# A change to a kernel

A Trainium2 kernel in Tile. Each change is traced through the code before it is run; then its result is given, and at the end why.

## The inputs

From the reference program:

~~~python
D_MODEL = 1024
BATCH = 1
SEQ = 2048
DEPTH = 1
RET_HEADS = 4
RET_DK = 128
RET_DV = 256
RET_CHUNK = 128
ROPE_BASE = 10000.0
ATT_HEADS = 8
ATT_DH = 64
DILATED_PATTERNS = ((128, 1), (512, 4), (2048, 16))
NUM_BUCKETS = 32
MAX_DISTANCE = 1024
N_GROUPS = 4
EXPERTS_PER_GROUP = 4
N_EXPERTS = N_GROUPS * EXPERTS_PER_GROUP
TOP_K = 2
D_EXPERT = 512
MOE_BLOCK = 128
DEEPNORM_ALPHA = (2.0 * DEPTH) ** 0.25
DEEPNORM_BETA = (8.0 * DEPTH) ** -0.25
LN_EPS = 1e-5
NEG_INF = -1e30
RET_QK_W = RET_HEADS * RET_DK
RET_V_W = RET_HEADS * RET_DV
ATT_W = ATT_HEADS * ATT_DH
IN_SPLITS = (RET_QK_W, RET_QK_W, RET_V_W, RET_V_W, ATT_W, ATT_W, ATT_W, D_MODEL, D_MODEL)
IN_OFFSETS = tuple(int(v) for v in np.cumsum((0,) + IN_SPLITS))
IN_COLS = IN_OFFSETS[-1]
SPLIT_POINTS = list(IN_OFFSETS[1:-1])
kernel_name = 'hybrid_retention_dilated_hmoe_block'
~~~

The reference program's inputs, by name, type and shape:

~~~text
x: float32 [1, 2048, 1024]
w_in: float32 [1, 1024, 6656]
ret_decay_fwd: float32 [1, 4]
ret_decay_bwd: float32 [1, 4]
ret_gn_g: float32 [1, 1024]
w_proj_ret: float32 [1, 1024, 1024]
rel_bias: float32 [32, 8]
w_proj_attn: float32 [1, 512, 1024]
w_out: float32 [1, 1024, 1024]
ln1_g: float32 [1, 1024]
ln1_b: float32 [1, 1024]
router_w_group: float32 [1, 1024, 4]
router_b_group: float32 [1, 4]
router_w_expert: float32 [1, 1024, 16]
router_b_expert: float32 [1, 16]
w_gate: float32 [1, 16, 1024, 512]
w_up: float32 [1, 16, 1024, 512]
w_down: float32 [1, 16, 512, 1024]
ln2_g: float32 [1, 1024]
ln2_b: float32 [1, 1024]
~~~

## The kernel

This version passes the check below. Parts that the changes do not touch are left out, as marked.

~~~python
import math
from contextlib import ExitStack
import numpy as np
import concourse.bass as bass
import concourse.bacc as bacc
import concourse.tile as tile
from concourse import mybir
from concourse.bass_utils import run_bass_kernel_spmd
F32 = mybir.dt.float32
F32R = mybir.dt.float32r
BF16 = mybir.dt.bfloat16
I32 = mybir.dt.int32
AF = mybir.ActivationFunctionType
OP = mybir.AluOpType
AX = mybir.AxisListType
T, D = 2048, 1024
NT = T // 128
RH, DK, DV = 4, 128, 256
AH, DH = 8, 64
NB = 32
NE, FE = 16, 512
ALPHA = 2.0 ** 0.25
EPS = 1e-5
BIG = 1e30
EV = 3
PATTERNS = ((128, 1), (512, 4), (2048, 16))
QA, KA, VA, GR, GA = 3072, 3584, 4096, 4608, 5632
QR, KR, VR, SG = 0, 512, 1024, 2048
class Ring:
    def __init__(self, views):
        self.views = views
        self.i = 0
    def next(self):
        v = self.views[self.i % len(self.views)]
        self.i += 1
        return v
class Region:
    def __init__(self, g, name, side="left"):
        self.name, self.n = name, 0
        self.guard = g.tc.tile_pool(name=name, bufs=1, side=side, reuse_waits="tile")
        self.pool = self.guard.__enter__()
    def t(self, elems, dt=F32):
        self.n += 1
        return self.pool.tile([128, elems], dt, name=f"{self.name}_{self.n}")[:]
    def ring(self, elems, n, dt=F32):
        return Ring([self.t(elems, dt) for _ in range(n)])
    def close(self):
        self.guard.__exit__(None, None, None)
def ap3(src, off, dims):
    return bass.AP(tensor=src.tensor, offset=src.offset + off, ap=[list(d) for d in dims])
class K:
    pass
def split(nc, hi, lo, src):
    nc.scalar.activation(hi, src, AF.Copy)
    nc.vector.tensor_sub(lo, src, hi)
class H:
    def __init__(self, g):
        self.g = g
        self.xs, self.slot = {}, {i: i for i in range(4)}
        self.left = Region(g, "h")
        self.add_x(self.left, 0, 1)
        w = lambda: self.left.t(1024, F32R).rearrange("p (k c) -> p k c", k=2)
        self.wr = Ring([(w(), w()) for _ in range(5)])
        self.raw = self.left.ring(1024, 2)
        self.rt, self.tmp = self.left.ring(384, 2), self.left.t(512)
        self.xT = g.xT.rearrange("k p t -> p k t")
        self.w_in = g.w_in.rearrange("(k p) c -> p k c", p=128)
    def add_x(self, region, *slots):
        for i in slots:
            self.xs[i] = [region.t(4096, F32R).rearrange("p (k t) -> p k t", k=8) for _ in range(2)]
    def tok_tiles(self):
        self.e = Region(self.g, "he")
        self.ev = self.e.ring(1024, EV)
    def qk_tiles(self):
        self.e = Region(self.g, "hq")
        self.e1, self.e8 = self.e.ring(512, 3), self.e.ring(2048, 2)
    def load_x(self, gi, slot, parts=range(4)):
        nc = self.g.nc
        hi, lo = self.xs[slot]
        self.slot[gi] = slot
        for k in range(2 * parts[0], 2 * parts[-1] + 2, 2):
            raw = self.raw.next().rearrange("p (k c) -> p k c", k=2)
            nc.sync.dma_start(raw, self.xT[:, k:k + 2, gi * 512:(gi + 1) * 512])
            split(nc, hi[:, k:k + 2, :], lo[:, k:k + 2, :], raw)
    def load_w(self, off, parts=range(4)):
        nc, res = self.g.nc, []
        for k2 in parts:
            hi, lo = self.wr.next()
            raw = self.raw.next().rearrange("p (k c) -> p k c", k=2)
            nc.sync.dma_start(raw, self.w_in[:, 2 * k2:2 * k2 + 2, off:off + 512])
            split(nc, hi, lo, raw)
            res.append((hi, lo))
        return res
    def prod_tok(self, ps, w, t):
        xh, xl = self.xs[self.slot[t // 4]]
        c = slice((t % 4) * 128, (t % 4) * 128 + 128)
        for k in range(8):
            hi, lo = w[k // 2]
            for n, (s, m) in enumerate(((xh, hi), (xh, lo), (xl, hi))):
                self.g.nc.tensor.matmul(ps, s[:, k, c], m[:, k % 2, :], start=k + n == 0, stop=k * 3 + n == 23)
            if k in (2, 5):
                yield
        yield
    def prod_first(self, w, gi):
        xh, xl = self.xs[self.slot[gi]]
        ps = [self.g.bank() for _ in range(4)]
        for k2, (hi, lo) in enumerate(w):
            for t in range(4):
                c = slice(t * 128, t * 128 + 128)
                for k in (2 * k2, 2 * k2 + 1):
                    for n, (s, m) in enumerate(((xh, hi), (xh, lo), (xl, hi))):
                        self.g.nc.tensor.matmul(ps[t], s[:, k, c], m[:, k % 2, :], start=k + n == 0, stop=k * 3 + n == 23)
        return {4 * gi + t: ps[t] for t in range(4)}
    def prod_t(self, ps, w, m, gi):
        xh, xl = self.xs[self.slot[gi]]
        c = slice(m * 128, m * 128 + 128)
        for k in range(8):
            hi, lo = w[k // 2]
            for n, (s, x) in enumerate(((hi, xh), (lo, xh), (hi, xl))):
                self.g.nc.tensor.matmul(ps, s[:, k % 2, c], x[:, k, :], start=k + n == 0, stop=k * 3 + n == 23)
            if k in (2, 5):
                yield
        yield
    def qk_att(self, kind, w):
# ... lines 125 to 128 left out
        def parts(hi, lo, src):
            nc.scalar.activation(hi, src, AF.Copy, scale=sc)
            nc.vector.scalar_tensor_tensor(lo, src, sc, hi, op0=OP.mult, op1=OP.subtract)
        for m in range(4):
            rows = slice(m * 128, (m + 1) * 128)
            hi, lo = self.e8.next(), self.e8.next()
            for gi in range(4):
                ps = g.bank()
                yield from self.prod_t(ps, w, m, gi)
                if q:
                    for p, d4 in ((0, 1), (1, 4)):
# ... lines 140 to 143 left out
                        for i, t in enumerate((h2, l2)):
                            nc.sync.dma_start(v(g.d_q[p, i, rows, :])[:, :, n * gi:n * gi + n], v(t))
                s = slice(32 * gi, 32 * gi + 32)
                v = lambda t: t.rearrange("p (r n) -> p r n", r=16)
                parts(v(hi.bitcast(F32R))[:, :, s], v(lo.bitcast(F32R))[:, :, s], ps.rearrange("p (n r) -> p r n", r=16))
            for i, t in enumerate((hi, lo)):
                nc.sync.dma_start((g.d_q[2, i] if q else g.d_k[i])[rows, :], t)
        self.e.close()
    def tokens(self, kind, dst, c0, w, groups, done={}):
        g, nc = self.g, self.g.nc
        for t2 in (2 * gi + i for gi in groups for i in range(2)):
            e = self.ev.next()
            if kind in ("qr", "kr"):
# ... lines 157 to 159 left out
            for tt in range(2):
# ... lines 161 to 165 left out
                if kind in ("qr", "kr"):
# ... lines 167 to 175 left out
                    nc.gpsimd.tensor_tensor(es, es, self.tmp, op=OP.add)
                elif tt:
                    nc.scalar.activation(es, ps, AF.Copy)
                else:
# ... lines 180 to 182 left out
def stream_h1(g, h):
    right = Region(g, "hx", "right")
    h.add_x(right, 2, 3)
    h.tok_tiles()
    few, start, w = h.raw, Region(g, "start"), []
    h.raw = Ring(few.views + start.ring(1024, 2).views)
    for k in range(4):
# ... lines 190 to 195 left out
    yield from h.tokens("va", g.d_va, 0, w, (2, 3), h.prod_first(w, 2))
    bt = Region(g, "bias")
    tmp = bt.ring(1160, 2)
    phase_bias(g, tmp)
# ... lines 200 to 203 left out
    yield from h.qk_att("ka", h.load_w(KA))
    right.close()
def stream_h2(g, h):
    h.tok_tiles()
    cols = [("qr", g.d_qr, 0, QR), ("kr", g.d_kr, 0, KR)]
    for d, off in ((g.d_vr, VR), (g.d_g, SG), (g.d_gr, GR), (g.d_ga, GA)):
        cols += [("", d, 0, off), ("", d, 512, off + 512)]
    for groups in ((2, 3), (0, 1)):
        for kind, dst, c0, off in cols:
            w = h.load_w(off)
            for i, gi in enumerate(groups):
                yield from h.tokens(kind, dst, c0, w, (gi,))
                if gi >= 2 and off == cols[-1][3]:
                    h.load_x(i, i)
def phase_bias(g, ev):
# ... lines 219 to 227 left out
    for p in range(3):
        nc.gpsimd.dma_start(ap3(g.d_toep, p * 8 * 128 * 385, [[128 * 385, 8], [385, 128], [1, 384]]),
                          f3[:8, p, None, :].to_broadcast([8, 128, 384]))
def att_tiles():
    for i in range(16):
        a, b = max(8 * i - 4, 0), min(8 * i + 12, 128)
        yield 0, 128 * i, 128 * i, 1, (0, 1, 16, a, b - a, a - (8 * i - 4))
    for r in range(4):
        for j in range(4):
            a, b = max(32 * j - 16, 0), min(32 * j + 48, 128)
            yield 1, 512 * r + 128 * j, 512 * j + r, 4, (r, 4, 4, a, b - a, a - (32 * j - 16))
    for r in range(16):
        yield 2, 128 * r, r, 16, (r, 1, 1, 0, 128, 0)
def stream_att(g, h):
    nc, mem = g.nc, Region(g, "at", "right")
    KH, KL, Q = ([mem.t(2048, F32R) for _ in range(2)] for _ in range(3))
    bias = mem.t(1280).rearrange("p (h k) -> p h k", h=2)
# ... lines 245 to 247 left out
    def load(hp, p, j, n=512):
        c = slice(512 * j, 512 * j + n)
        for i in range(2):
            o = (128 * hp + 64 * i) * T + 512 * j
            if p == 0:
                for l, t in enumerate((KH[i], KL[i])):
                    nc.gpsimd.dma_start(t[:, c], ap3(g.d_k, l * 512 * T + o, [[0, 2], [T, 64], [1, n]]))
            nc.gpsimd.dma_start(Q[i][:, c], ap3(g.d_q, 2 * p * 512 * T + o, [[512 * T, 2], [T, 64], [1, n]]))
        if j == 0:
            w = 128 if p == 2 else 256
            nc.sync.dma_start(bias[:, :, 256 * p:256 * p + w],
                              ap3(g.d_toep, (p * 8 + 2 * hp) * 128 * 385 + (191 if p == 2 else 127),
                                  [[384, 128], [128 * 385, 2], [1, w]]))
    def scores(st):
# ... lines 262 to 265 left out
        for c in range(nch):
            src = ap3(g.d_va, (16 * n0 + r0 + c * rs * nr // 2) * 512 + 128 * hp,
                      [[rs * 512, nr // nch], [16 * 512, nn], [1, 128]][nr == 1:])
            nc.sync.dma_start(v[:cw, c, :], src)
        ot = st["ot"] = orr.next()
        wn = (16, 64, 128)[p]
        def keys(t):
            w = t.rearrange("p (r n) -> p r n", r=16)
            return w[:, r0:r0 + rs * (nr - 1) + 1:rs, n0:n0 + nn]
# ... lines 275 to 280 left out
        for e in range(2):
            pe = pr.next()[:, :nr * nn]
            st["pe"].append(pe)
            bv = bias[:, e, 256 * p:256 * p + nr * wn].rearrange("p (n r) -> p r n", n=wn)[:, :, drop:drop + nn]
            nc.vector.tensor_tensor_reduce(out=r3(pe), in0=r3(ps[:, e, :nr * nn]), in1=bv, scale=1.0, scalar=3e38,
# ... lines 286 to 288 left out
    def transposes(st):
        nch, cw = st["nch"], st["cw"]
        pts = g.bank("att").rearrange("p (h c q) -> p h c q", h=2, c=2)
        pt = st["pt"] = ptr.next().rearrange("p (h c q) -> p h c q", h=2, c=2)
        for e in range(2):
            for c in range(nch):
                nc.tensor.transpose(pts[:cw, e, c, :], st["pe"][e][:, c * cw:(c + 1) * cw], ident)
        (nc.vector.tensor_copy if st["j"] % 2 == 0 else nc.scalar.copy)(pt[:cw, :, :nch, :], pts[:cw, :, :nch, :])
    def values(st):
        hp, p, q0, row0, rstep, _ = st["unit"]
        nch, cw, pt, v, ot = st["nch"], st["cw"], st["pt"], st["v"], st["ot"]
        po = g.bank("att")
        for e in range(2):
            for c in range(nch):
                nc.tensor.matmul(po[:, 64 * e:64 * e + 64], pt[:cw, e, c, :], v[:cw, c, 64 * e:64 * e + 64],
                                 start=c == 0, stop=c == nch - 1)
        nc.vector.tensor_copy(ot[:, :128], po[:, :128])
        nc.sync.dma_start(ap3(g.d_o, ((4 * p + hp) * T + row0) * 132, [[rstep * 132, 128], [1, 132]]), ot)
    units = [{"unit": (hp,) + t} for hp in range(4) for t in att_tiles()]
    n = len(units)
# ... lines 309 to 311 left out
    for j in range(n + 2):
        if j < n:
            units[j]["j"] = j
            scores(units[j])
            if j % 4 == 3 and j + 16 - j % 16 < n:
                load(*units[j + 16 - j % 16]["unit"][:2], j % 16 // 4)
            yield
            if j % 48 == 47 and j + 1 < n:
                for _ in range(4):
                    yield
            if j >= 48 + 6 and j % 48 in (6, 14, 22, 30):
                combine.load(j // 48 - 1, (j % 48 - 6) // 8)
            if j >= 48 + 6 and j % 48 in (10, 18, 26, 34):
                combine.store()
        if j % 5 == 0 and j // 5 < 35:
            r, dst = 128 * (j // 5), g.d_y
            if r >= 2 * T + 256:
                r, dst = T, g.d_x1
# ... lines 330 to 337 left out
    mem.close()
    g.wp = Region(g, "wp", "right")
    pairs = [load_proj(g, g.wp, k, h.raw.next()) for k in PROJ[:5]]
    r1 = stream_r1(g)
# ... lines 342 to 349 left out
class Combine:
    def __init__(self, g):
        self.g = g
        self.c = g.comb_c
        self.s = g.comb.ring(64, 2)
    def load(self, hp, i):
        nc, g, st = self.g.nc, self.g, self.s.next()
        c = self.c.rearrange("p (a b c) -> p a b c", a=3, b=4)
        for p in range(3):
            nc.sync.dma_start(c[:, p], ap3(g.d_o, ((4 * p + hp) * T + 512 * i) * 132, [[132, 128], [128 * 132, 4], [1, 132]]))
        m, s = (st[:, 8 * i:8 * i + 8].rearrange("p (b e) -> p b e", b=4) for i in range(2))
        w = st[:, 16:40].rearrange("p (a b e) -> p a b e", a=3, b=4)
# ... lines 362 to 379 left out
    def store(self):
        nc, g, (hp, i) = self.g.nc, self.g, self.at
        c = self.c.rearrange("p (a b c) -> p a b c", a=3, b=4)
        ps, t = g.bank("att"), self.c[:, 528:1040]
        for b in range(4):
            nc.tensor.transpose(ps[:, 128 * b:128 * b + 128], c[:, 0, b, :128], g.ident)
        nc.vector.tensor_copy(t, ps)
        nc.sync.dma_start(ap3(g.d_at, 4 * i * 128 * 512 + 128 * hp, [[512, 128], [128 * 512, 4], [1, 128]]),
                          t.rearrange("p (b q) -> p b q", b=4))
def decay_tables(g, t):
    nc = g.nc
    raw = t[:, 0:8]
    for d, src in enumerate((g.ret_decay_fwd, g.ret_decay_bwd)):
        nc.sync.dma_start(raw[:, 4 * d:4 * d + 4], ap3(src, 0, [[0, 128], [1, 4]]))
    col = t[:, 8:16]
    nc.sync.dma_start(col[:, :5], g.poscol)
# ... lines 396 to 422 left out
def heads(t, d):
    return t.rearrange("p (h d) -> p h d", d=d)
def stream_r1(g):
    nc, mem = g.nc, Region(g, "r1", "right")
    kr, br, vr, sr = mem.ring(512, 2), mem.ring(512, 2), mem.ring(1024, 2), mem.ring(1024, 3)
    zb, cd = g.zx[:, 8:12], g.zx[:, 20:24]
    S = sr.next()
    nc.vector.memset(S, 0.0)
    nc.sync.dma_start(g.d_sb[NT - 1], S)
    for n in range(NT - 1, 0, -1):
# ... lines 433 to 449 left out
        S = S2
        nc.sync.dma_start(g.d_sb[n - 1], S)
    mem.close()
PROJ = list(range(8, 12)) + list(range(8))
def passes(a, w):
    return ((a[0], w[0]), (a[0], w[1]), (a[1], w[0]))
def load_proj(g, mem, k, raw, pair=None):
    pair = pair or [mem.t(1024, F32R) for _ in range(2)]
    g.nc.sync.dma_start(raw, g.w_proj[k])
    split(g.nc, *pair, raw)
    return pair
def stream_m1(g):
    nc, left, right = g.nc, Region(g, "m1l"), Region(g, "m1r", "right")
    ring = left.ring
    qr, kr, vr, gr, sbr = ring(512, 2), ring(512, 2), ring(1024, 2), ring(1024, 2), ring(1024, 1)
    fr, tr, mr, sfr = ring(512, 3), ring(512, 3), ring(512, 1), ring(1024, 2)
    yr, u1, gn, smr = ring(1024, 1), ring(1024, 1), left.t(1024), ring(64, 2)
    g.wpair.update({k: [right.t(1024, F32R) for _ in range(2)] for k in PROJ[5:]})
    ring = right.ring
    gtr, atr, ath, atl = ring(2048, 1), ring(512, 2), ring(512, 1, F32R), ring(512, 1, F32R)
    oth, otl = ring(1024, 2, F32R), ring(1024, 2, F32R)
# ... lines 471 to 476 left out
    def ret_load(n):
        rows = slice(128 * n, 128 * n + 128)
        q, k, v, gg = qr.next(), kr.next(), vr.next(), gr.next()
        for t, d in ((q, g.d_qr), (k, g.d_kr), (v, g.d_vr), (gg, g.d_g)):
            nc.sync.dma_start(t, d[rows, :])
        return q, k, v, gg
    def back_load(n):
        state["sb"] = sbr.next()
        nc.sync.dma_start(state["sb"], g.d_sb[n])
    def ret(n):
# ... lines 487 to 491 left out
        S = state["S"]
# ... lines 493 to 498 left out
        T = []
        for h in range(4):
# ... lines 501 to 504 left out
            t = tr.next()
            T.append(t)
            nc.scalar.copy(t, ps)
            yield
# ... lines 509 to 557 left out
    def proj_load(n):
        rows = slice(128 * n, 128 * n + 128)
        ar, gt = atr.next(), gtr.next()
        nc.sync.dma_start(ar, g.d_at[n])
        nc.sync.dma_start(gt[:, :1024], g.d_ga[rows, :])
        nc.sync.dma_start(gt[:, 1024:], g.d_gr[rows, :])
        return ar, gt
    def proj(n):
# ... lines 566 to 570 left out
        for part in range(2):
            x = (ah, al) if part == 0 else (oh, ol)
            ks = range(8, 12) if part == 0 else range(8)
            for j in range(2):
                c = slice(512 * j, 512 * j + 512)
                ps = g.bank()
                for k in ks:
                    kk = 128 * (k - ks[0])
                    for i, (a, w) in enumerate(passes(x, g.wpair[k])):
                        nc.tensor.matmul(ps, a[:, kk:kk + 128], w[:, c], start=k == ks[0] and i == 0,
                                         stop=k == ks[-1] and i == 2)
                    if k % 2:
                        yield
# ... lines 584 to 602 left out
    for k in PROJ[5:]:
        load_proj(g, None, k, raw.next(), g.wpair[k])
    nc.sync.dma_start(gn, ap3(g.ret_gn_g, 0, [[0, 128], [1, 1024]]))
    for n in range(NT):
        if n:
# ... lines 608 to 616 left out
    left.close()
    g.m2w = Region(g, "m2w")
    g.pairs = [[g.m2w.t(2048, F32R) for _ in range(2)] for _ in range(4)]
    g.wout = [[t[:, 1024 * i:1024 * i + 1024] for t in p] for p in g.pairs for i in range(2)]
# ... lines 621 to 626 left out
    for _ in proj(NT - 1):
        pass
    right.close()
    g.wp.close()
    g.comb.close()
# ... lines 632 to 645 left out
class Router:
    def __init__(self, g, mem):
# ... lines 648 to 651 left out
        self.tri, self.one, self.acc = mem.t(128, BF16), mem.t(128, BF16), mem.t(20, BF16)
# ... lines 653 to 655 left out
        nc.sync.dma_start(self.w, g.router_w)
        nc.sync.dma_start(self.b, ap3(g.router_b, 0, [[0, 128], [1, 20]]))
        nc.sync.dma_start(self.c, g.routecst)
        nc.sync.dma_start(tri, g.tri)
# ... lines 660 to 662 left out
        nc.vector.memset(self.acc, 0.0)
        nc.sync.dma_start(empty[:, :1024], ap3(g.empty, 0, [[0, 128], [1, 1024]]))
        nc.sync.dma_start(empty[:, 1024:], g.gempty)
        nc.sync.dma_start(g.d_slot.rearrange("(p c) o -> p (c o)", p=128), empty[:, :1024])
        nc.sync.dma_start(g.d_gslot.rearrange("(p c) o -> p (c o)", p=128), empty[:, 1024:])
        self.last = []
    def route(self, n0, B, L):
# ... lines 670 to 672 left out
        def new(*d):
            n = int(np.prod(d)) * B
            v = t[:, o[0]:o[0] + n]
            o[0] += n
            names = " ".join("abc"[:len(d)])
            return v.rearrange(f"p (n {names}) -> p n {names}", n=B, **{"abc"[i]: d[i] for i in range(len(d))}) if d else v
        def wide(v, *d):
            return v.to_broadcast([128, B, *d])
        i4, i4m, eb = self.c[:, 0:4], self.c[:, 4:8], self.c[:, 8:28]
        G, E = L[:, :, 0:4], L[:, :, 4:20].rearrange("p n (a b) -> p n a b", a=4)
        def first_max(v, m, oh):
            nc.vector.tensor_reduce(m, v, axis=AX.X, op=OP.max)
            nc.vector.tensor_tensor(oh, v, wide(m[:, :, None], 4), op=OP.is_equal)
            nc.vector.scalar_tensor_tensor(oh, oh, -8.0, wide(i4[:, None, :], 4), op0=OP.mult, op1=OP.add)
            k = new()
            nc.vector.tensor_reduce(k, oh, axis=AX.X, op=OP.min)
            nc.vector.tensor_tensor(oh, wide(i4m[:, None, :], 4), wide(k[:, :, None], 4), op=OP.is_equal)
# ... lines 690 to 701 left out
        nc.vector.tensor_sub(x, v2, v1)
        nc.scalar.activation(x, x, AF.Exp)
        w = self.tok[:, n0:n0 + B, :, 2].bitcast(F32)
        nc.vector.scalar_tensor_tensor(gw, x, 1.0, gw, op0=OP.add, op1=OP.mult)
        nc.vector.reciprocal(gm, gw)
        nc.vector.tensor_copy(w[:, :, 0], gm)
        nc.vector.tensor_mul(w[:, :, 1], gm, x)
        for O, oh in ((O1, oh1), (O2, oh2)):
            nc.vector.tensor_tensor(O, wide(goh[:, :, :, None], 4, 4), wide(oh[:, :, None, :], 4, 4), op=OP.mult)
        Os = new(10).bitcast(BF16)
        flat = lambda v: v.rearrange("p n a b -> p n (a b)")
        nc.vector.tensor_add(Os[:, :, :16], flat(O1), flat(O2))
        nc.vector.tensor_copy(Os[:, :, 16:], goh)
        def finish():
            ps = g.bank("att")
            for b in range(B):
                r = ps[:, 20 * b:20 * b + 20]
                nc.tensor.matmul(r, self.one, self.acc, start=True, stop=False)
                for bb in range(b):
                    nc.tensor.matmul(r, self.one, Os[:, bb, :], start=False, stop=False)
                nc.tensor.matmul(r, self.tri, Os[:, b, :], start=False, stop=True)
            nc.vector.tensor_tensor(rk, ps[:, :20 * B].rearrange("p (n e) -> p n e", n=B), wide(eb[:, None, :], 20),
                                    op=OP.add)
            for b in range(B):
                nc.vector.tensor_add(self.acc, self.acc, Os[:, b, :])
            sl = g.slot.rearrange("p (n c) -> p n c", c=3)[:, n0:n0 + B]
            for c, (O, r) in enumerate(((flat(O1), rk[:, :, :16]), (flat(O2), rk[:, :, :16]), (goh, rk[:, :, 16:]))):
                nc.vector.tensor_mul(O, O, r)
                s = new()
                nc.vector.tensor_reduce(s, O, axis=AX.X, op=OP.add)
                nc.vector.tensor_copy(sl[:, :, c], s)
            for c in range(3):
                for b in range(B):
                    i = nc.gpsimd.indirect_dma_start(
                        out=g.d_gslot if c == 2 else g.d_slot,
                        out_offset=bass.IndirectOffsetOnAxis(ap=sl[:, b, c:c + 1], axis=0),
                        in_=self.tok[:, n0 + b, 0, 0:1] if c == 2 else self.tok[:, n0 + b, c, :], in_offset=None)
                    for p in self.last:
                        g.tc.declare_no_dep(i.ins, p.ins, reason="other slots")
                    self.last.append(i)
        return finish
    def counts(self):
        g = self.g
        nc, t = g.nc, self.tmp.next()
        ps = g.bank("att")
        nc.tensor.matmul(ps[:, :20], self.one, self.acc, start=True, stop=True)
        c, m, b = t[:, 0:20], t[:, 20:340].rearrange("p (e j) -> p e j", e=20), t[:, 340:360]
        nc.vector.tensor_copy(c, ps[:, :20])
        nc.vector.tensor_tensor(m, c[:, :, None].to_broadcast([128, 20, 16]),
                                self.c[:, None, 28:44].to_broadcast([128, 20, 16]), op=OP.is_gt)
        nc.vector.tensor_reduce(b, m, axis=AX.X, op=OP.add)
        nc.vector.tensor_copy(g.cnt[:, :20], c)
        nc.vector.tensor_copy(g.cnt[:, 20:], b)
def stream_m2(g):
    nc, mem = g.nc, Region(g, "m2", "right")
    mr, mh, ml = mem.ring(1024, 2), mem.ring(1024, 2, F32R), mem.ring(1024, 2, F32R)
    xr, zr, tr = mem.ring(1024, 2), mem.ring(1024, 4), mem.ring(1024, 2)
    gain, shift = mem.t(1024), mem.t(1024)
    sr, lr = mem.ring(16, 2), mem.ring(80, 2)
    for t, d in ((gain, g.ln1_g), (shift, g.ln1_b)):
        nc.sync.dma_start(t, ap3(d, 0, [[0, 128], [1, 1024]]))
    R = Router(g, mem)
    st, ready = {}, {}
    def load(n):
        m, h, l, x = mr.next(), mh.next(), ml.next(), xr.next()
        nc.sync.dma_start(m, g.d_m[n])
        nc.sync.dma_start(x, g.x[128 * n:128 * n + 128, :])
        split(nc, h, l, m)
        ready[n] = h, l, x
    def mix(n):
        h, l, x = ready.pop(n)
        z = zr.next()
        if n + 1 < NT:
            load(n + 1)
        for j in range(2):
            c = slice(512 * j, 512 * j + 512)
            ps = g.bank()
            for k in range(8):
                kk = slice(128 * k, 128 * k + 128)
                for i, (a, w) in enumerate(passes((h, l), g.wout[k])):
                    nc.tensor.matmul(ps, a[:, kk], w[:, c], start=k + i == 0, stop=k * 3 + i == 23)
                if k % 2:
                    yield
            nc.vector.scalar_tensor_tensor(z[:, c], x[:, c], ALPHA, ps, op0=OP.mult, op1=OP.add)
        layer_norm(g, z, sr.next(), gain, shift)
        nc.sync.dma_start(g.d_x1[128 * n:128 * n + 128, :], z)
        st[n] = z
    sizes = [4, 4, 4, 3, 1]
    starts = {sum(sizes[:i]): b for i, b in enumerate(sizes)}
    cur = {}
    def logits(n):
        z, t = st.pop(n), tr.next()
        for j in range(2):
            ps = g.bank("att")
            for i in range(4):
                k = 4 * j + i
                nc.tensor.transpose(ps[:, 128 * i:128 * i + 128], z[:, 128 * k:128 * k + 128], g.ident)
            nc.scalar.copy(t[:, 512 * j:512 * j + 512], ps)
            yield
        if n in starts:
            cur.update(n0=n, B=starts[n], L=lr.next())
        L = cur["L"][:, :20 * cur["B"]].rearrange("p (n c) -> p n c", c=20)
        ps = g.bank("att")
        for k in range(8):
            nc.tensor.matmul(ps[:, :20], t[:, 128 * k:128 * k + 128], R.w[:, k, :], start=k == 0, stop=k == 7)
        nc.vector.tensor_add(L[:, n - cur["n0"], :], ps[:, :20], R.b)
        yield
        if n == cur["n0"] + cur["B"] - 1:
            cur["finish"] = R.route(cur["n0"], cur["B"], L)
    load(0)
    g.moe = MoE(g)
    for n in range(NT + 2):
        finish = cur.pop("finish", None)
        weave(mix(n) if n < NT else iter(()), logits(n - 2) if n > 1 else iter(()), 0.4)
        if finish:
            finish()
    cur.pop("finish")()
    R.counts()
    mem.close()
class MoE:
    def __init__(self, g):
        self.g, self.mem = g, Region(g, "mw")
        t, v8 = self.mem.t, lambda v: v.rearrange("p (k c) -> p k c", k=8)
        gu = [[t(2048, F32R) for _ in range(2)]] + g.pairs
        self.gur = Ring([[v8(v) for v in p] for p in gu])
        self.dnr = Ring([[t(1024, F32R) for _ in range(2)] for _ in range(4)])
        self.raw = self.mem.ring(1024, 3)
        self.wg, self.wd = {(0, 0): self.load_gu(0, 0)}, {(0, k): self.load_dn(0, k) for k in range(4)}
    def load_gu(self, e, m):
        nc, p = self.g.nc, self.gur.next()
        for j in range(2):
            r, c = self.raw.next().rearrange("p (k c) -> p k c", k=4), slice(4 * j, 4 * j + 4)
            nc.sync.dma_start(r, self.g.w_gu[e, m, :, c, :])
            split(nc, p[0][:, c], p[1][:, c], r)
        return p
    def load_dn(self, e, k):
        nc, p, r = self.g.nc, self.dnr.next(), self.raw.next()
        nc.sync.dma_start(r, self.g.w_dn[e, k])
        split(nc, *p, r)
        return p
    def gather(self, dst, src, idx):
        return self.g.nc.gpsimd.indirect_dma_start(out=dst, out_offset=None, in_=src,
                                                   in_offset=bass.IndirectOffsetOnAxis(ap=idx, axis=0))
    def scatter(self, dst, idx, src):
        return self.g.nc.gpsimd.indirect_dma_start(out=dst, out_offset=bass.IndirectOffsetOnAxis(ap=idx, axis=0),
                                                   in_=src, in_offset=None)
    def tiles(self):
        g, t = self.g, self.mem2.t
        def part(k, n):
            return t(k * n, F32R).rearrange("p (k t) -> p k t", k=k)
        self.dnr.views.insert(self.dnr.i % 4, [t(1024, F32R) for _ in range(2)])
        self.dnr.i %= 4
        self.x, self.h, self.o = ([part(k, n), part(k, n)] for k, n in ((8, 256), (4, 256), (8, 128)))
        self.xg, self.yr = self.mem2.ring(1024, 2), self.mem2.ring(1024, 2)
        self.sr, self.hr = self.mem2.ring(256, 2), self.mem2.ring(256, 2)
        self.ir = Ring([t(12, I32).rearrange("p (b c) -> p b c", c=4) for _ in range(4)])
        self.il = t(4, I32).rearrange("p (b c) -> p b c", c=4)
    def to_t(self, x, xt, c):
        g = self.g
        for j in range(2):
            ps = g.bank("att")
            for i in range(4):
                k = 4 * j + i
                g.nc.tensor.transpose(ps[:, 128 * i:128 * i + 128], x[:, 128 * k:128 * k + 128], g.ident)
            split(g.nc, *(t[:, 4 * j:4 * j + 4, c] for t in xt), ps.rearrange("p (k t) -> p k t", k=4))
    def fetch(self, e):
        idx, x = self.ir.next(), [self.xg.next(), self.xg.next()]
        self.g.nc.gpsimd.dma_start(idx, ap3(self.g.d_slot, 4 * e * T, [[4, 128], [512, 3], [1, 4]]))
        for b in range(2):
            self.gather(x[b], self.g.d_x1, idx[:, b, 0:1])
        return idx, x
    def gate_up(self, m, w):
        nc, ps = self.g.nc, self.g.bank()
        for u in range(2):
            for k in range(8):
                c = slice(128 * u, 128 * u + 128)
                for i, (x, y) in enumerate(passes(w, self.x)):
                    nc.tensor.matmul(ps[:, 256 * u:256 * u + 256], x[:, k, c], y[:, k, :],
                                     start=k + i == 0, stop=k * 3 + i == 23)
        s, h = self.sr.next(), self.hr.next()
        nc.scalar.activation(s, ps[:, :256], AF.Silu)
        nc.vector.tensor_mul(h, s, ps[:, 256:])
        split(nc, *(t[:, m, :] for t in self.h), h)
    def down(self, wd, idx):
        nc, g, n = self.g.nc, self.g, idx.shape[1]
        ps = [(b, j, g.bank()) for b in range(n) for j in range(2)]
        for ks in ((0, 1, 2), (3,)):
            for b, j, p in ps:
                for k in ks:
                    for i, (a, w) in enumerate(passes(self.h, wd[k])):
                        nc.tensor.matmul(p, a[:, k, 128 * b:128 * b + 128], w[:, 512 * j:512 * j + 512],
                                         start=k + i == 0, stop=k * 3 + i == 11)
        for b, j, p in ps:
            if j == 0:
                y = self.yr.next()
            w, c = idx[:, b, 2:3].bitcast(F32), slice(512 * j, 512 * j + 512)
            if j == 0:
                nc.scalar.activation(y[:, c], p, AF.Copy, scale=w)
            else:
                nc.vector.tensor_scalar(y[:, c], p, w, None, op0=OP.mult)
                i = self.scatter(g.d_y, idx[:, b, 1:2], y)
                for p in self.reads:
                    g.tc.declare_no_dep(i.ins, p.ins, reason="rows of other groups")
    def more(self, wg, wd, idx, x):
        nc, g = self.g.nc, self.g
        self.to_t(x, self.o, slice(0, 128))
        ho = self.yr.next()
        for m in range(4):
            ps = g.bank()
            for k in range(8):
                for i, (a, w) in enumerate(passes(self.o, wg[m])):
                    nc.tensor.matmul(ps[:, :256], a[:, k, :], w[:, k, :], start=k + i == 0, stop=k * 3 + i == 23)
            s = self.sr.next()
            nc.scalar.activation(s[:, :128], ps[:, :128], AF.Silu)
            nc.vector.tensor_mul(ho[:, 128 * m:128 * m + 128], s[:, :128], ps[:, 128:256])
        ps = g.bank("att")
        for k in range(4):
            nc.tensor.transpose(ps[:, 128 * k:128 * k + 128], ho[:, 128 * k:128 * k + 128], g.ident)
        split(nc, *(t[:, :, :128] for t in self.h), ps.rearrange("p (k t) -> p k t", k=4))
        self.down(wd, idx)
    def final_tiles(self, mem, n):
        self.gain, self.shift = mem.t(1024), mem.t(1024)
        self.fx, self.fy, self.st = mem.ring(1024, n), mem.ring(2048, n), mem.ring(16, n)
        self.gi = Ring([mem.t(5, I32), mem.t(1, I32)])
        for t, d in ((self.gain, self.g.ln2_g), (self.shift, self.g.ln2_b)):
            self.g.nc.sync.dma_start(t, ap3(d, 0, [[0, 128], [1, 1024]]))
    def rows(self, idx):
        x, y = self.fx.next(), self.fy.next()
        self.gather(x, self.g.d_x1, idx)
        self.reads.append(self.gather(y, ap3(self.g.d_y, 0, [[2048, T + 128], [1, 2048]]), idx))
        return idx, x, y
    def final(self, idx, x, y):
        nc, g = self.g.nc, self.g
        nc.vector.scalar_tensor_tensor(x, x, ALPHA, y[:, :1024], op0=OP.mult, op1=OP.add)
        nc.vector.tensor_add(x, x, y[:, 1024:])
        layer_norm(g, x, self.st.next(), self.gain, self.shift)
        self.scatter(g.out, idx, x)
    def finals(self, q, ahead):
        ix = self.gi.views[0]
        self.g.nc.gpsimd.dma_start(ix, ap3(self.g.d_gslot, q * T, [[1, 128], [128, 5], [1, 1]]))
        todo = [self.rows(ix[:, b:b + 1]) for b in range(ahead)]
        yield
        for b in range(ahead, 5):
            self.final(*todo.pop(0))
            todo.append(self.rows(ix[:, b:b + 1]))
            yield
        for t in todo:
            self.final(*t)
    def final_more(self, q):
        nc, g, tc = self.g.nc, self.g, self.g.tc
        cnt = nc.values_load(g.cnt[0:1, 16 + q:17 + q], min_val=0, max_val=T)
        with tc.If(cnt > 640):
            nb = nc.values_load(g.cnt[0:1, 36 + q:37 + q], min_val=5, max_val=16)
            with tc.For_i(5, nb, 1) as i:
                ix = self.gi.views[1]
                nc.sync.dma_start(ix, g.d_gslot[bass.ds(i * 128 + q * T, 128), :])
                self.final(*self.rows(ix))
    def run(self):
        g, nc, tc = self.g, self.g.nc, self.g.tc
        self.mem2, self.reads = Region(g, "moe", "right"), []
        self.tiles()
        fin = iter(())
        nxt = self.fetch(0)
        self.final_tiles(self.mem2, 1)
        for b in range(2):
            self.to_t(nxt[1][b], self.x, slice(128 * b, 128 * b + 128))
        for e in range(NE):
            idx = nxt[0]
            if e % 4:
                next(fin, None)
            elif e:
                fin = self.finals(e // 4 - 1, 1)
            if e + 1 < NE:
                nxt = self.fetch(e + 1)
            wg = [self.wg.pop((e, m), None) or self.load_gu(e, m) for m in range(4)]
            wd = [self.wd.pop((e, k), None) or self.load_dn(e, k) for k in range(4)]
            if e + 1 < NE:
                self.wg[e + 1, 0], self.wd[e + 1, 0] = self.load_gu(e + 1, 0), self.load_dn(e + 1, 0)
            for m in range(4):
                self.gate_up(m, wg[m])
            next(fin, None)
            if e + 1 < NE:
                for b in range(2):
                    self.to_t(nxt[1][b], self.x, slice(128 * b, 128 * b + 128))
            xo = self.xg.next()
            self.gather(xo, g.d_x1, idx[:, 2, 0:1])
            self.down(wd, idx[:, :2])
            cnt = nc.values_load(g.cnt[0:1, e:e + 1], min_val=0, max_val=T)
            with tc.If(cnt > 256):
                self.more(wg, wd, idx[:, 2:3], xo)
                with tc.If(cnt > 384):
                    nb = nc.values_load(g.cnt[0:1, 20 + e:21 + e], min_val=3, max_val=16)
                    with tc.For_i(3, nb, 1) as i:
                        ix = self.il
                        nc.sync.dma_start(ix[:, 0, :], g.d_slot[bass.ds(i * 128 + e * T, 128), :])
                        self.gather(xo, g.d_x1, ix[:, 0, 0:1])
                        self.more(wg, wd, ix[:, 0:1], xo)
        self.mem2.close()
        self.mem.close()
        g.m2w.close()
        mem = Region(g, "fin")
        self.final_tiles(mem, 4)
        for _ in self.finals(3, 4):
            pass
        for q in range(4):
            self.final_more(q)
        mem.close()
def weave(a, b, ratio):
    acc = 0.0
    for _ in a:
        acc += ratio
        while acc >= 1.0:
            acc -= 1.0
            next(b, None)
    for _ in b:
        pass
def constants():
    c = {}
    half = DK // 2
    inv = np.power(np.float32(10000.0), -np.arange(half, dtype=np.float32) / np.float32(half)).astype(np.float32)
    ang = np.arange(T, dtype=np.float32)[:, None] * inv[None, :]
    cos, sin = np.cos(ang).astype(np.float32), np.sin(ang).astype(np.float32)
    rot = np.concatenate([cos, -sin, sin], axis=1).reshape(NT, 128, 192).transpose(1, 0, 2)
    c["rot"] = np.stack([rot, (rot * np.float32(DK ** -0.5)).astype(np.float32)], axis=1)
    delta = np.arange(384) - 191
    c["onehot"] = np.zeros((NB, 3, 384), np.float32)
    c["far"] = np.zeros((8, 3, 384), np.float32)
    for p, (win, dil) in enumerate(PATTERNS):
        b = buckets(delta * dil)
        c["onehot"][b, p, np.arange(384)] = 1.0
        c["far"][:, p] = np.where(np.abs(delta) <= win // (2 * dil), 0.0, BIG).astype(np.float32)
    p = np.arange(128, dtype=np.float32)
    c["poscol"] = np.stack([127 - p, p + 1, p, 128 - p, 0 * p + 128], axis=1)
    d = p[None, :] - p[:, None]
    c["diff"] = np.stack([np.maximum(d, 0), np.maximum(-d, 0), (d >= 0).astype(np.float32),
                          (d <= 0).astype(np.float32)], axis=1)
    e = np.arange(16, dtype=np.float32)
    c["routecst"] = np.tile(np.concatenate([e[:4], e[:4] - 8, T * e, T * e[:4], 128 * e, np.zeros(116, np.float32)]), (128, 1))
    c["tri"] = (p[:, None] < p[None, :]).astype(np.float32)
    tok = np.arange(16, dtype=np.int32)[None, :, None] * 128 + np.arange(128, dtype=np.int32)[:, None, None]
    ch = np.arange(2, dtype=np.int32)[None, None, :]
    c["tokid"] = np.stack([tok + 0 * ch, 2 * tok + ch, 0 * tok + 0 * ch, 0 * tok + 0 * ch], axis=3).reshape(128, 128)
    row = np.arange(256, dtype=np.int32)
    c["empty"] = np.stack([0 * row, 2 * T + row % 128, 0 * row, 0 * row], axis=1).reshape(1024)
    c["gempty"] = (T + np.arange(4 * T, dtype=np.int32) % 128).reshape(128, 64)
    c["identity"] = np.eye(128, dtype=np.float32)
    return c
def buckets(rel):
    half, exact = NB // 2, NB // 4
    n = np.abs(rel)
    large = exact + (np.log(np.maximum(n, 1).astype(np.float32) / np.float32(exact))
                     / np.float32(math.log(1024 / exact)) * np.float32(half - exact)).astype(np.int32)
    return np.where(rel > 0, half, 0) + np.where(n < exact, n, np.minimum(large, half - 1))
def layouts(i):
    f = np.ascontiguousarray
    a = {}
    x = np.asarray(i["x"])[0]
    a["x"] = f(x)
    a["xT"] = f(x.T.reshape(8, 128, T))
    a["w_in"] = f(np.asarray(i["w_in"])[0])
    for n in ("ret_decay_fwd", "ret_decay_bwd", "ret_gn_g"):
        a[n] = f(np.asarray(i[n])[0])
    a["w_proj"] = f(np.concatenate([np.asarray(i["w_proj_ret"])[0], np.asarray(i["w_proj_attn"])[0]]).reshape(12, 128, D))
    for n in ("w_out", "ln1_g", "ln1_b", "ln2_g", "ln2_b"):
        a[n] = f(np.asarray(i[n])[0])
    w = np.concatenate([np.asarray(i["router_w_group"])[0], np.asarray(i["router_w_expert"])[0]], axis=1)
    a["router_w"] = f(w.reshape(8, 128, 20).transpose(1, 0, 2))
    a["router_b"] = f(np.concatenate([np.asarray(i["router_b_group"])[0], np.asarray(i["router_b_expert"])[0]]))
    gu = np.stack([np.asarray(i["w_gate"])[0], np.asarray(i["w_up"])[0]]).reshape(2, NE, 8, 128, 4, 128)
    a["w_gu"] = f(gu.transpose(1, 4, 3, 2, 0, 5).reshape(NE, 4, 128, 8, 256))
    a["w_dn"] = f(np.asarray(i["w_down"])[0].reshape(NE, 4, 128, D))
    a["rel_bias"] = f(np.asarray(i["rel_bias"]))
    a.update({k: f(v) for k, v in constants().items()})
    return a
SCRATCH = {"d_q": ((3, 2, 512, T), F32), "d_k": ((2, 512, T), F32),
           "d_va": ((T, 512), F32), "d_qr": ((T, 512), F32), "d_kr": ((T, 512), F32), "d_vr": ((T, 1024), F32),
           "d_g": ((T, 1024), F32), "d_toep": ((3, 8, 128 * 385), F32), "d_o": ((3, 4, T, 132), F32),
           "d_gr": ((T, 1024), F32), "d_ga": ((T, 1024), F32),
           "d_at": ((NT, 128, 512), F32), "d_sb": ((NT, 128, 1024), F32), "d_m": ((NT, 128, 1024), F32),
           "d_x1": ((T + 128, 1024), F32), "d_slot": ((NE * T, 4), I32), "d_gslot": ((4 * T, 1), I32),
           "d_y": ((2 * T + 256, 1024), F32)}
def body(tc, ctx, aps, out, dbg=None, phases=None):
    nc = tc.nc
    g = K()
    g.tc, g.nc = tc, nc
    for k, v in aps.items():
        setattr(g, k, v)
    g.out = out
    for k, (s, d) in SCRATCH.items():
        if dbg is not None and k in dbg:
            setattr(g, k, dbg[k])
        else:
            setattr(g, k, tc.dram_tile(list(s), d, name=k))
    mem = Region(g, "const")
    g.ident, g.neghalf, g.zx = mem.t(128), mem.t(1), mem.t(24)
    g.slot, g.cnt, g.zero = mem.t(48, I32), mem.t(40, I32), mem.t(128)
    nc.vector.memset(g.zero, 0.0)
    nc.sync.dma_start(g.ident, g.identity)
    nc.vector.memset(g.neghalf, -0.5)
    psum = ctx.enter_context(tc.tile_pool(name="ps", bufs=4, space=bass.MemoryType.PSUM))
    g.bank = lambda tag="main": psum.tile([128, 512], F32, name="bank_" + tag, tag=tag)
    on = lambda p: phases is None or p in phases
    with tc.manual_schedule(engines={mybir.EngineType.PE}):
        h = H(g)
        for _ in stream_h1(g, h):
            pass
        g.comb = Region(g, "comb", "right")
        g.comb_c, g.dec = g.comb.t(1584), g.comb.t(512)
        decay_tables(g, g.comb_c)
        weave(stream_h2(g, h), stream_att(g, h), 1.4)
        h.e.close()
        h.left.close()
        if on("m1"):
            stream_m1(g)
        if on("m2"):
            stream_m2(g)
        if on("moe"):
            g.moe.run()
    mem.close()
def kernel(**inputs):
    a = layouts(inputs)
    nc = bacc.Bacc("TRN2", target_bir_lowering=False, num_devices=1)
    aps = {n: nc.dram_tensor(f"in_{n}_dram", v.shape, mybir.dt.from_np(v.dtype), kind="ExternalInput").ap()
           for n, v in a.items()}
    out = nc.dram_tensor("out_0_dram", (T + 128, D), F32, kind="ExternalOutput").ap()
    with tile.TileContext(nc) as tc:
        with ExitStack() as ctx:
            body(tc, ctx, aps, out)
    r = run_bass_kernel_spmd(nc, [{f"in_{n}_dram": v for n, v in a.items()}], core_ids=[0])
    return r.results[0]["out_0_dram"][:T].reshape(1, T, D)
~~~

## The check

Each version is built for the chip and then run in the instruction-level simulator with its race detector on. The run must end, and the outputs must be finite and agree with the reference within bounds. A version can fail by a data race, a semaphore race, a deadlock, NaN or inf, wrong values, a read of memory that it has not written, or a refusal by the build. The simulator fills memory that was never written with NaN and refuses most reads of bytes that still belong to an earlier tile. Tile gives a tile its slot at its first write; tiles of one tag take their slots in the order in which the code first writes them, while other ready work may be reordered; a deadlock over slots is found when the kernel is built.

## Change 1, to the kernel above

~~~diff
--- before.py
+++ after.py
@@ -967,10 +967,6 @@
             self.to_t(nxt[1][b], self.x, slice(128 * b, 128 * b + 128))
         for e in range(NE):
             idx = nxt[0]
-            if e % 4:
-                next(fin, None)
-            elif e:
-                fin = self.finals(e // 4 - 1, 1)
             if e + 1 < NE:
                 nxt = self.fetch(e + 1)
             wg = [self.wg.pop((e, m), None) or self.load_gu(e, m) for m in range(4)]
@@ -979,13 +975,17 @@
                 self.wg[e + 1, 0], self.wd[e + 1, 0] = self.load_gu(e + 1, 0), self.load_dn(e + 1, 0)
             for m in range(4):
                 self.gate_up(m, wg[m])
-            next(fin, None)
+                if m == 1 and e % 4:
+                    next(fin, None)
+                elif m == 1 and e:
+                    fin = self.finals(e // 4 - 1, 1)
             if e + 1 < NE:
                 for b in range(2):
                     self.to_t(nxt[1][b], self.x, slice(128 * b, 128 * b + 128))
             xo = self.xg.next()
             self.gather(xo, g.d_x1, idx[:, 2, 0:1])
             self.down(wd, idx[:, :2])
+            next(fin, None)
             cnt = nc.values_load(g.cnt[0:1, e:e + 1], min_val=0, max_val=T)
             with tc.If(cnt > 256):
                 self.more(wg, wd, idx[:, 2:3], xo)
~~~

### Trace

1. The hunks, in order.
   - Hunk 1 removes the top-of-loop step of `fin` and the creation of `finals(e // 4 - 1, 1)`, so `fetch(e + 1)` and the weight loads now come first.
   - Hunk 2a places that pair inside the `gate_up` loop, after m = 1.
   - Hunk 2b moves the second `next(fin, None)` from before `to_t`, `xo` and `down` to after `down`, ahead of `values_load` and `tc.If`.
   - Touched memory includes `fx`, `fy` and `st` (rings of one), `gi.views[0]`, `d_gslot`, `d_x1`, `d_y`, `g.out` and the list `self.reads`. No printed line of `finals`, `rows` or `final` takes a PSUM bank; `layer_norm` is left out.

2. Does the generator still run to its end? `finals(q, 1)` yields once after the first `rows`, then once for each b = 1..4; a sixth call does the last `final`.
   - e = 0: m = 1 meets neither branch, and the late call hits `iter(())`. For e = 1..3 both calls are empty.
   - e = 4: created at m = 1; call 1 after `down`. e = 5: calls 2 and 3. e = 6: calls 4 and 5. e = 7: call 6 at m = 1 finishes it, and the late call returns None.
   - e = 8 replaces an exhausted generator. e = 12..15 repeats this for q = 2, ending at e = 15, m = 1.
   - For m = 0, 2 and 3 both conditions contain `m == 1`, so neither branch runs. All six steps happen for each group.

3. Are group rows complete when read? At e = 4 the first `self.gather(y, ap3(self.g.d_y, ...), idx)` follows `down` of expert 4 and the conditional block of expert 3. Group 0 needs experts 0 to 3. Nothing exempts this read from earlier writes: `declare_no_dep(i.ins, p.ins, ...)` names a later scatter and an earlier read. The gather keeps its edge to the scatters before it, and the scatters keep theirs among themselves. Reading later only adds earlier scatters to wait for, so no value becomes stale.

4. Can a scatter of the same group be exempted from a read that must precede it? Reads of group 0 enter `self.reads` at e = 4 to 6; scatters after that belong to experts 4 and up, which write rows of tokens in other groups. The last printed `finals(3, 4)` follows the loop, with no scatter after it. Real token rows stay disjoint.

5. What of dump rows? Empty slots scatter to 2T + row % 128. Empty group slots read view row T + r, which is `d_y` rows 2T + 2r and 2T + 2r + 1, so the two sets can overlap. The accesses are unordered by declaration.
   - Before the change, block 4 was gathered ahead of `down(6)`, so scatters of `down(6)`, the conditional of 6, and later ones were exempt.
   - Now it is gathered after `down(6)`, with a kept edge to those scatters; only the conditional of 6 and later ones remain exempt.
   - Blocks 1 and 3 stay ahead of `down(5)` and `down(6)`; blocks 0 and 2 move behind `down(4)` and `down(5)`.
   - Each exempted set is equal or smaller. The dump rows' values reach only `out` rows T and above, dropped by `[:T]`. No new unordered pair arises, though timings shift.

6. Do the one-deep buffers hold? With `ahead` = 1, `todo` holds one entry: `final` consumes x and y and scatters x before `rows` refills them. The moved positions keep this order, and Tile orders the refill behind the scatter and the vector reads. `ix` is rewritten at e = 8 after call 6 of the old generator. Each holds.

7. Does the earlier `fetch` disturb anything? It takes an `ir` entry of four and both `xg` buffers; `xo` is still taken after `to_t`. Finals use neither ring. `idx` of expert e is another entry from that of e + 1. The `xo` gather keeps its place ahead of `down`, so `more` still receives it.

8. Could waits form a cycle? At e = 5, m = 1 the vector ops of `final` wait for a gather issued at e = 4, which waits for the scatters of `down(4)`. Those need matmuls of expert 4 and activations already issued. PE keeps code order by `manual_schedule`; `gate_up(2)` and later matmuls feed none of these. Every edge points backwards in the code. The conditional now starts with a gather of y outstanding, as an ordinary dependency, not as an operand of the block.

9. Engine and memory rules: operands and instructions are the printed ones, moved only. No tile is added, so space is unchanged. `layer_norm` is left out and rests on unseen lines, but its arguments are the same.

10. Weighing: generator counts match, data reads move later behind kept edges, and exempted pairs do not grow. The riskiest new access is the `d_y` gather straight after `down`; it is closed by the one-way `declare_no_dep`, which leaves the read waiting for prior scatters. The forecast is a pass, with the remaining doubt on dump-row timing near `tc.If`.

Verdict before the run: it passes the check (chance of passing: 87 in 100).

### Result

The version failed with a data race.

~~~text
RaceCondition: Single-core race (core 0)
READ(d_y_74) without proper synchronization with prior op WRITE(d_y_74) that updates DMASW0_49 to 672, but this READ only waited on DMASW0_49 >= 656. Both are SDMA packets (numbered per (queue, engine) ring, over the whole run, in the order their producers registered them): prior is packet #303 on SWDGE queue 0 (qPoolDynamic) engine 13; current is packet #304 on SWDGE queue 0 (qPoolDynamic) engine 6: different SDMA engines of one queue, and nothing but a waited semaphore orders packets across engines. Remedy: wait the earlier DMA's semaphore before issuing the later one, or keep every packet o [cut]
Prior Instruction I-24978 :  PL DMACopy wait:S[Activation_49]>=1580 out=[dt.float32@d_y_74_set:[[1024, 4352], [1, 1024]]] in=[dt.float32@moe_12_17056_set:[[1024, 128], [1, 1024]], dt.int32@moe_19_17063_set+9:[[12, 128], [1, 1]], R[Pool_last_index_24976]] queue=qPoolDynamic mode=Copy oob_is_err=True cce_op=AluOpType.bypass single_packet=False ant_dge_precooked=False  update:S[DMASW0_49]+=16
Current Instruction I-24803 :  PL DMACopy wait:S[DMASW3_49]>=656 out=[dt.float32@moe_25_17076_set:[[2048, 128], [1, 2048]]] in=[dt.float32@d_y_74_set:[[2048, 2176], [1, 2048]], dt.int32@moe_27_17078_set+4:[[5, 128], [1, 1]], R[Pool_last_index_24801]] queue=qPoolDynamic mode=Copy oob_is_err=True cce_op=AluOpType.bypass single_packet=False ant_dge_precooked=False  update:S[DMASW3_49]+=16
~~~

## Trying a fix

I-24978 writes `d_y` with index offset 9, `idx[:, 2, 1:2]`: the scatter that `more` reaches through `down`. It raises DMASW0_49 to 672. I-24803 reads `d_y` with `ix` offset 4, block 4, and counts DMASW0_49 only to 656. Call 5 makes that gather at e = 6, 10 or 14. Hunk 2b's late `next(fin, None)` puts it just before `tc.If`; it ran after the scatter, though traced first. `declare_no_dep` removed their only edge. "rows of other groups" is false for dump rows: a scatter can write 4096 + r, a gather reads 4096 + 2r and 4096 + 2r + 1. A repair must order each read before later scatters. Dropping the exemption covers every expert and block; moving the call back leaves them without that edge. Router's exempted scatters use distinct slots.

~~~diff
--- before.py
+++ after.py
@@ -900,7 +900,5 @@
             else:
                 nc.vector.tensor_scalar(y[:, c], p, w, None, op0=OP.mult)
-                i = self.scatter(g.d_y, idx[:, b, 1:2], y)
-                for p in self.reads:
-                    g.tc.declare_no_dep(i.ins, p.ins, reason="rows of other groups")
+                self.scatter(g.d_y, idx[:, b, 1:2], y)
     def more(self, wg, wd, idx, x):
         nc, g = self.g.nc, self.g
~~~

Every scatter into `d_y` now keeps its edge to the gathers traced before it, inside `tc.If` and its loop as well, so the block 4 gather must finish before the conditional scatter. The added edges point backwards in the code, and the gather's own waits are on earlier finals and scatters, so no cycle should form. No tile or count changes. The remaining risk is a different schedule exposing another hazard around the conditional blocks; it looks small. Chance of passing: 88 in 100.

The patched version passed the check.

The run confirms that `d_y` reads and scatters pass the check with the edge restored; the patched version was not run on a chip. The patch cures the race and keeps the moved calls. It gives up the overlap of scatters with earlier reads of real rows, which are disjoint. The list `self.reads` is now filled to no use. "A repair must order each read before later scatters" is too strict: the pair that the message names would also be ordered if the read waited for the scatter. "Router's exempted scatters use distinct slots" partly rests on left-out lines, so it is only likely.

## Why change 1 failed

The rule that decides stands in the message: nothing but a waited semaphore orders packets across engines. In the passing kernel the same exemption stood, but the read preceded `to_t`, the `xo` gather and `down`; likely that placement alone kept it first.

Only the checker objects: `O` is `goh` times `oh`, so both experts lie in one group and real rows are disjoint; dump rows reach only discarded `out` rows. That `goh` marks one group rests partly on left-out lines.

The trace in hindsight. Step 5 had the pair in hand: "only the conditional of 6 and later ones remain exempt". It then concluded "No new unordered pair arises", by comparing the size of the exempted sets with the earlier code. What likely mattered was how close the exempted partners now stood.

Step 3, with "earlier", and step 10, with "prior", mean earlier in the code. With the edge to a later scatter removed, the scheduler may turn the two round, and the read then follows a write it does not wait for. So step 10's "it is closed by the one-way `declare_no_dep`" is false. The stated check allows ready work to be reordered, and only PE is under `manual_schedule`. The patched version restores that edge.

Steps 4 and 5 were right that values stay correct, but the check judges the accesses, and a scatter and a gather can meet on dump rows of `d_y`. The counts in step 2 hold. Step 8 says that the conditional starts with a gather of `y` outstanding "as an ordinary dependency". That is false: the gather was in `self.reads`, so it had no edge to the `d_y` scatter in the conditional.

To carry over. When a change moves an access that `declare_no_dep` exempts, test the pair in both issue orders, especially beside a conditional. Disjoint real rows protect the values, yet the race check still judges the dump rows that two indirect accesses share.
